# A change to a kernel

A Trainium2 kernel in raw Bass. Each change is traced through the code before it is run; then its result is given, and at the end why.

## The inputs

From the reference program:

~~~python
D_MODEL = 1024
BATCH = 1
SEQ = 256
DEPTH = 4
DEC_BATCH = 8
DEC_SEQ = 1
PAST_LEN = 256
PAGE_SIZE = 128
N_MIXERS = 3
N_RET_LAYERS = (DEPTH + 2) // 3
N_POOL_LAYERS = (DEPTH + 1) // 3
N_ATT_LAYERS = DEPTH // 3
RET_HEADS = 4
RET_DK = D_MODEL // RET_HEADS
RET_DV = 2 * D_MODEL // RET_HEADS
RET_CHUNK = 128
RET_IN = 2 * RET_HEADS * RET_DK + 2 * RET_HEADS * RET_DV
POOL_WINDOWS = (2, 4, 8, 16)
POOL_GROUPS = len(POOL_WINDOWS)
POOL_GW = D_MODEL // POOL_GROUPS
POOL_PREV = max(POOL_WINDOWS) - 1
ATT_GROUPS = ((128, 1), (512, 4), (2048, 16))
ATT_HEADS = 16
ATT_DH = D_MODEL // ATT_HEADS
ATT_IN = len(ATT_GROUPS) * 3 * ATT_HEADS * ATT_DH
FFN_HIDDEN = ((8 * D_MODEL + 3 * 256 - 1) // (3 * 256)) * 256
NORM_EPS = 1e-6
GN_EPS = 1e-5
NEG_INF = -1e30
kernel_name = 'hybrid_retention_pool_dilated_decoder_step'
_drawn_inputs = setup_inputs
def setup_inputs(seed: int = 0) -> dict:
    key = jax.random.key(seed)
    ks = jax.random.split(key, 16)
    d = D_MODEL
    def nrm(k, shape, scale=1.0):
        return jax.random.normal(k, shape, jnp.float32) * scale
    wb = [min(w, PAST_LEN) for (w, _) in ATT_GROUPS]
    return {
        'x_prompt': nrm(ks[0], (BATCH, SEQ, d)),
        'x_sample': nrm(ks[1], (DEC_BATCH, DEC_SEQ, d)),
        'state_ret': nrm(ks[2], (N_RET_LAYERS, DEC_BATCH, RET_HEADS, RET_DK, RET_DV)),
        'state_pool': nrm(ks[3], (N_POOL_LAYERS, DEC_BATCH, POOL_PREV, d)),
        'cache_kv_g0': nrm(ks[4], (N_ATT_LAYERS, DEC_BATCH, wb[0], 2, ATT_HEADS, ATT_DH)),
        'cache_kv_g1': nrm(ks[5], (N_ATT_LAYERS, DEC_BATCH, wb[1], 2, ATT_HEADS, ATT_DH)),
        'cache_kv_g2': nrm(ks[6], (N_ATT_LAYERS, DEC_BATCH, wb[2], 2, ATT_HEADS, ATT_DH)),
        'norm_gains': 1.0 + nrm(ks[7], (DEPTH, 4, d), 0.05),
        'w_in_ret': nrm(ks[8], (N_RET_LAYERS, d, RET_IN), d ** -0.5),
        'w_out_ret': nrm(ks[9], (N_RET_LAYERS, RET_HEADS * RET_DV, d), (RET_HEADS * RET_DV) ** -0.5),
        'w_grp_pool': nrm(ks[10], (N_POOL_LAYERS, POOL_GROUPS, POOL_GW, POOL_GW), POOL_GW ** -0.5),
        'scale_pool': 1.0 + nrm(ks[11], (N_POOL_LAYERS, d), 0.1),
        'w_in_attn': nrm(ks[12], (N_ATT_LAYERS, d, ATT_IN), d ** -0.5),
        'w_out_attn': nrm(ks[13], (N_ATT_LAYERS, d, d), d ** -0.5),
        'w_ffn_in': nrm(ks[14], (DEPTH, d, 2 * FFN_HIDDEN), d ** -0.5),
        'w_ffn_out': nrm(ks[15], (DEPTH, FFN_HIDDEN, d), FFN_HIDDEN ** -0.5),
    }
def setup_inputs(seed=0):
    import zlib
    import numpy as np
    out = dict(_drawn_inputs(seed))
    spreads = {}
    factors = {}
    for name, (base, spread) in spreads.items():
        noise = np.random.default_rng([zlib.crc32(name.encode()), seed]).standard_normal(out[name].shape)
        drawn = base * np.exp(spread * noise) if base else spread * noise
        out[name] = __import__('jax').numpy.asarray(drawn.astype(out[name].dtype))
    for name, factor in factors.items():
        out[name] = (out[name] * factor).astype(out[name].dtype)
    return out
~~~

## The kernel

This version passes the check below. Parts that the changes do not touch are left out, as marked.

~~~python
from contextlib import ExitStack
import numpy as np
import concourse.bass as bass
from concourse import mybir
F32 = mybir.dt.float32
F32R = mybir.dt.float32r
ALU = mybir.AluOpType
ACT = mybir.ActivationFunctionType
AX = mybir.AxisListType
P = 128
D = 1024
# ... lines 12 to 17 stand in the diff
KF = FFN // P
RH, RDK, RDV = 4, 256, 512
AH, ADH = 16, 64
# ... lines 21 to 25 left out
UC = 256
# ... lines 27 to 80 left out
def trunk(nc, io):
# ... lines 82 to 89 left out
    for sub in range(N_SUB):
# ... lines 91 to 127 left out
    for sub in range(N_SUB):
        end = where[sub + 1, "in"] if sub + 1 < N_SUB else NU
        whole = sub % 2 == 0 and sub // 2 % 3 == 0
        after = sub % 2 == 1 and sub // 2 % 3 == 0
# ... lines 132 to 139 left out
    for sub in range(N_SUB):
# ... lines 141 to 150 left out
    POOL_SUB, ATT_SUB = 2, 4
# ... lines 152 to 161 left out
    def sums_at(sub):
        return sub + 1 - (1 if sub > POOL_SUB else 0)
    ctx = ExitStack()
    with ctx:
        def sb(name, shape, dt=F32, stack=ctx):
            return stack.enter_context(nc.sbuf_tensor(name, shape, dt))
        def sem(name):
            return ctx.enter_context(nc.semaphore(name))
        acc = ctx.enter_context(nc.psum_tensor("acc", [P, 4, 512], F32))
        mix = ctx.enter_context(nc.psum_tensor("mix", [P, 4, 512], F32))
# ... lines 172 to 174 left out
        xT = sb("xT", [P, KD, T])
        y = sb("y", [P, KD, T])
        sq = sb("sq", [P, KD, T])
# ... lines 178 to 183 left out
        std = sb("std", [P, T])
        rstd_post = sb("rstd_post", [P, T])
        rstd_pre = sb("rstd_pre", [P, T])
        warm = sb("warm", [P, 1])
        ident, ones = tbase[:, 0:P], tbase[:, P:2 * P]
        eps_rms, eps_gn = tbase[:, 2 * P:2 * P + 1], tbase[:, 2 * P + 1:2 * P + 2]
# ... lines 190 to 215 left out
        with ExitStack() as s:
# ... lines 217 to 220 left out
            prev = sb("prev", [DECB * PREV, D], F32, s)
            prev_sum = sb("prev_sum", [P, KD, DECB], F32, s)
            tail = sb("tail", [P, KD, PREV + DECB], F32, s)
            pout = sb("pout", [PREV + DECB, D], F32, s)
# ... lines 225 to 235 left out
            qsel = sb("qsel", [P, 2, P], F32R, s)
        with ExitStack() as s:
# ... lines 238 to 243 stand in the diff
        DT_off = tret[:, RH * P:2 * RH * P].rearrange("p (h n) -> p h n", h=RH)
        zeta = tret[:, 2 * RH * P:2 * RH * P + 2 * RH]
        one_b = tret[:, 2 * RH * P + 2 * RH:RET_TAB]
        oT = y[:, :, :].rearrange("p (r v) t -> p r v t", r=2)
        gT = sq[:, :, :].rearrange("p (r v) t -> p r v t", r=2)
        gstd = std
        av = sq[:, 0:2, :]
        akrow = sq[:, 4:6, 0:UC]
        dprod = sq[:, 2:4, 0:UC]
        dP, dst = sq[0:32, 6, 0:UC], sq[0:32, 7, 2 * P:2 * P + 4]
        dS = sq[:, 7, 0:64].rearrange("p (x b h) -> p x b h", x=2, b=DECB)
        dPT = sq[:, 7, 64:128].rearrange("p (x n) -> p x n", x=2)
        nmax, lsum, rl = rstd_post[:, 0:4], rstd_post[:, 4:8], rstd_post[:, 8:12]
        nmax_part = rstd_post[:, 12:16].rearrange("p (b x) -> p b x", b=2)
        qstage = sq[:, 7, 132:180].rearrange("p (t r) -> p t r", t=2)
        sc = (sc0, sc1)
        TB = (tatt[:, 0:3 * P], tatt[:, 3 * P:6 * P])
        def blocks_at(n):
            r = {}
            for pair in range(8):
                at = 8 + 9 * (pair // 2) + 4 * (pair % 2)
                for block, (score, turn, value) in enumerate(((0, 1, 2), (1, 3, None), (2, 4, 5))):
# ... lines 266 to 280 left out
        def scores_in(i):
            late = (pair_at[ATT_SUB, "out"] + 1) % 2
            return mix[:, 2:4, 0:3 * P] if i <= 18 else acc[:, 2 * late:2 * late + 2, 0:3 * P]
# ... lines 284 to 286 left out
        hi_split, lo_by_dve, lo_by_pool = sem("hi_split"), sem("lo_by_dve"), sem("lo_by_pool")
        unit_done, half_done, acc_read = sem("unit_done"), sem("half_done"), sem("acc_read")
        init_turned, init_read = sem("init_turned"), sem("init_read")
# ... lines 290 to 296 stand in the diff
        h_hi_ready, h_lo_ready = sem("h_hi_ready"), sem("h_lo_ready")
        tab_ret, stack_zeroed = sem("tab_ret"), sem("stack_zeroed")
        st_landed = [sem(f"st_landed{i}") for i in range(ST)]
# ... lines 300 to 329 left out
            dpv_read = (sem("qb_done"), sem("qb_read"), sem("ds_ready"), sem("ds_turned"), sem("dmax_ready"),
                        sem("dp_exp"), sem("drl_ready"), sem("dp_ready"), sem("dpt_done"), sem("dpt_ready"), sem("dpv_done"),
                        sem("dpv_read"))
# ... lines 333 to 338 stand in the diff
            def cache_piece(quad, kv, g):
                buf, landed = ((kc, kc_in), (vc, vc_in))[kv]
                cols = slice(quad * UC, (quad + 1) * UC)
                if g == 0:
                    src = cache0[0].rearrange("b w t h e -> w b t (h e)")[:, :, kv, cols]
                    sp.dma_start(buf[:, :, 0, :], src).then_inc(landed, 16)
                elif g == 1:
                    src = cache1[0].rearrange("b (w s) t h e -> w b s t (h e)", s=4)[:, :, 0, kv, cols]
                    sp.dma_start(buf[0:64, :, 1, :], src).then_inc(landed, 16)
                else:
                    src = cache2[0].rearrange("b (w s) t h e -> w b s t (h e)", s=16)[:, :, 0, kv, cols]
                    sp.dma_start(buf[64:80, :, 1, :], src).then_inc(landed, 16)
            def att_rows(m):
                quad, g, kind = m // 9, m % 9 // 3, m % 3
                sp.wait_ge(row_evac, 2 * (m // 3) + kind)
                cols = slice(quad * UC, (quad + 1) * UC)
                if kind == 2:
                    out = kv_p[g][0, 0].rearrange("w t h e -> w t (h e)")[:, 1, cols]
                    src = avrow[:, quad % 2, g]
                    if g == 0:
                        src = src[:, 1, :]
                    else:
                        out = out.rearrange("(c p) n -> p c n", p=P)
                    sp.dma_start(out, src).then_inc(row_stored[quad % 2], 16)
                sout = kv_s[g][0, :, 0].rearrange("b t h e -> b t (h e)")[:, kind - 1, cols]
                sp.dma_start(sout, srow[:, g, kind - 1, :]).then_inc(srow_stored[quad % 2], 16)
            sp.dma_start(x_rows[:, :, 0:D // 2], x_half[:, :, 0:D // 2]).then_inc(in_x, 16)
# ... lines 366 to 393 left out
            for half in range(2):
                cols = slice(512 * half, 512 * half + 512)
                sp.wait_ge(fin_by_act, 2 * half + 2)
                sp.dma_start(y_sample.rearrange("b s d -> (b s) d")[:, cols], srows_out[:, cols]).then_inc(stored, 16)
                sp.wait_ge(fin_by_dve, half + 1)
                sp.dma_start(y_prompt[0].rearrange("(c p) d -> p c d", p=P)[:, :, cols], rows_out[:, :, cols])\
# ... lines 400 to 402 left out
        def _(act):
            A = nc.scalar.activation
            def hi(u):
# ... lines 406 to 410 left out
                A(w_hi[:, u % SPL, 0:size[u]], raw[:, u % RAW, 0:size[u]], ACT.Copy).then_inc(hi_split, 1)
            def pre_norm(sub):
                kind = 0 if sub % 2 == 0 else 2
                for j in range(4):
                    for k in (2 * j, 2 * j + 1):
                        act.wait_ge(x_new, x_at(sub, k))
                        A(g_hi[:, k, :], xT[:, k, :], ACT.Copy,
                          scale=gains[:, k, 4 * (sub // 2) + kind:4 * (sub // 2) + kind + 1])\
                            .then_inc(g_hi_ready, 1)
                    act.wait_ge(x_new, x_at(sub, 2 * j + 1))
                    A(sq[:, 2 * j:2 * j + 2, :], xT[:, 2 * j:2 * j + 2, :], ACT.Square).then_inc(x_squared, 1)
                hi(where[sub, "in"] + 2)
                if sub == POOL_SUB:
# ... lines 424 to 430 stand in the diff
                    column = 17 if sub == POOL_SUB else 4 * (sub // 2) + kind
                    ins = A(y[:, k, :], y[:, k, :], ACT.Copy, scale=gains[:, k, column:column + 1])
                ins.then_inc(y_gained, 1)
            def post_square(sub, p):
                pair = pair_at[sub, "out"] + p
                if p < 3:
                    act.wait_ge(acc_read, pair + 1)
                    A(sq[:, 2 * p:2 * p + 2, :], y[:, 2 * p:2 * p + 2, :], ACT.Square).then_inc(y_squared, 1)
                    act.wait_ge(y_squared, 5 * sub + p + 1)
                    post_gain(sub, p)
                else:
                    for t in range(2):
                        if t == 0:
                            act.wait_ge(half_done, sums_at(sub))
                        else:
                            act.wait_ge(unit_done, out_end(sub))
                        A(sq[:, 6 + t, :], acc[:, 2 * (pair % 2) + t, 0:T], ACT.Square).then_inc(y_squared, 1)
            def root_table():
# ... lines 449 to 455 stand in the diff
            act.dma_start(few_rows[DECB:DECB + 16, :], gains_d.rearrange("l g d -> (l g) d")).then_inc(in_x, 16)
            act.dma_start(few_rows[DECB + 16:DECB + 17, :], scale_pool).then_inc(in_x, 16)
            act.dma_start(few_rows[0:DECB, :], x_sample.rearrange("b s d -> (b s) d")).then_inc(in_x, 16)
            act.dma_start(x_rows[:, :, D // 2:D], x_half[:, :, D // 2:D]).then_inc(in_rest, 16)
            def first_norm():
                for k in range(KD):
                    act.wait_ge(init_read, k + 1)
                    A(g_hi[:, k, :], xT[:, k, :], ACT.Copy, scale=gains[:, k, 0:1]).then_inc(g_hi_ready, 1)
# ... lines 464 to 466 left out
                for j in range(4):
                    A(sq[:, 2 * j:2 * j + 2, :], xT[:, 2 * j:2 * j + 2, :], ACT.Square).then_inc(x_squared, 1)
                hi(2)
                act.wait_ge(stat, 1)
                A(std[:], mix[:, 0, 0:T], ACT.Sqrt, bias=eps_rms, scale=1.0 / D).then_inc(std_ready, 1)
            def ret_mixer(sub):
# ... lines 473 to 488 left out
                def scale_to(end):
                    for n in range(grown[0], min(end, 32)):
                        g = 32 * r + n
                        act.wait_ge(st_landed[g % ST], 16 * (g // ST + 1))
                        A(st[:, g % ST], st[:, g % ST], ACT.Copy, scale=GAMMA[n // 8]).then_inc(st_scaled, 1)
# ... lines 494 to 499 left out
                def sample_rows(gh):
                    act.wait_ge(qs_done, 8 * (gh + 1))
                    A(o_rows[:], mix[:, 0, 0:P], ACT.Copy, scale=1.0 / 16).then_inc(o_rows_ready, 1)
                def sample_out(gh, par):
                    act.wait_ge(os_turned, gh + 1)
                    A(oT[:, par, :, SEQ:T], mix[:, 0, P:2 * P].rearrange("p (v r) -> p v r", v=4)[:, :, 0:DECB],
                      ACT.Copy).then_inc(os_ready, 1)
                def gn_square(h, late=False):
                    cols = gn_cols(h, late)
                    act.wait_ge(gn_cent, 5 * r + h + late + 1)
                    A(gsq[:, :, cols], oT[:, h % 2, :, cols], ACT.Square).then_inc(gn_sq, 1)
                def gn_sqrt(h, late=False):
                    cols = gn_cols(h, late)
# ... lines 513 to 515 left out
                def ro_split(h, late=False):
                    cols = gn_cols(h, late)
                    act.wait_ge(gn_out, 5 * r + h + late + 1)
                    A(ro_hi[:, 4 * h:4 * h + 4, cols], oT[:, h % 2, :, cols], ACT.Copy).then_inc(ro_hi_ready, 1)
# ... lines 520 to 523 left out
                for h in range(RH):
# ... lines 525 to 527 left out
                    for s in range(4):
# ... lines 529 to 539 left out
                        if s == 3:
                            if h == 0:
                                act.wait_ge(tab_ret, 16 * (r + 1))
                                A(sel[:], one_b, ACT.Copy).then_inc(sel_ready, 1)
# ... lines 544 to 551 left out
                            for c in range(2):
                                ins = A(kz[:, c], mix[:, 1, c * RDK:(c + 1) * RDK], ACT.Copy,
                                        scale=zeta[:, 2 * h + c:2 * h + c + 1])
# ... lines 555 to 569 left out
                    A(v_stack[0:8, :], mix[0:DECB, 2, :], ACT.Copy).then_inc(v_stack_hi, 1)
# ... lines 571 to 577 left out
                    for c in range(2):
                        act.wait_ge(o_done, 2 * gh + c + 1)
                        A(oT[:, par, :, c * P:(c + 1) * P],
                          mix[:, 1 - c, :].rearrange("p (v n) -> p v n", v=4), ACT.Copy).then_inc(o_ready, 1)
# ... lines 582 to 620 left out
            def ffn(sub):
# ... lines 622 to 624 left out
                for j in range(KF // 2):
# ... lines 626 to 631 left out
                    if sub == POOL_SUB - 1 and j == 7:
                        act.wait_ge(prev_summed, 1)
                        for g, w in enumerate(WINDOWS):
                            ins = A(prev_hi[:, 2 * g:2 * g + 2, :], prev_sum[:, 2 * g:2 * g + 2, :], ACT.Copy,
                                    scale=1.0 / w)
# ... lines 637 to 652 left out
                    A(h_hi[:, 2 * j:2 * j + 2, :], hid[:, j % 2], ACT.Copy).then_inc(h_hi_ready, 1)
# ... lines 654 to 662 left out
            def pool_mixer(sub):
                for g in range(4):
                    act.wait_ge(pooled, g + 1)
                    for k in (2 * g, 2 * g + 1):
                        ins = A(sq[:, k, :], y[:, k, :], ACT.Square, scale=gains[:, k, 16:17])
                        if k % 2 or g == 3:
                            ins.then_inc(y_squared, 1)
                    if g < 3:
                        act.wait_ge(y_squared, 5 * sub + g + 1)
# ... lines 672 to 675 left out
            def att_mixer(sub):
# ... lines 677 to 680 left out
                def row_out(n):
# ... lines 682 to 694 left out
                    A(srow[:, g, kv, :], mix[0:DECB, 3, 0:UC], ACT.Copy).then_inc(row_evac, 1)
# ... lines 696 to 699 left out
                    cols = slice(quad * UC, (quad + 1) * UC)
                    out = kv_p[g][0, 0].rearrange("w t h e -> w t (h e)")[:, 0, cols]
                    if g == 0:
                        src = dst[:, 1, :]
                    else:
                        out, src = out.rearrange("(c p) n -> p c n", p=P), dst
                    act.dma_start(out, src).then_inc(kv_stored, 16)
# ... lines 707 to 723 left out
                def turned_out(j):
                    act.wait_ge(pt_done, j + 1)
                    A(block_of(j), mix[:, 0:2, 0:3 * P], ACT.Copy).then_inc(pt_ready, 1)
                def decode(quad, s):
                    if s == 0:
                        act.wait_ge(qr_turned, quad + 1)
                        A(qs[0:3 * DECB, :], mix[0:3 * DECB, 2, 0:UC], ACT.Copy).then_inc(qs_hi, 1)
                    if s <= 3:
# ... lines 732 to 735 left out
                        A(qsel[:].rearrange("p b (j r) -> p (b j) r", j=8),
                          tatt[:, at:at + 16].unsqueeze(2).broadcast_to([P, 16, 16]), ACT.Copy).then_inc(qsel_ready, 1)
# ... lines 738 to 741 left out
                def decode_scaled(quad, s):
                    if s == 5:
                        act.wait_ge(drl_ready, quad + 1)
                        A(dP, dP, ACT.Copy, scale=dst[:, 2:3]).then_inc(dp_ready, 1)
# ... lines 746 to 755 left out
                def ao_hi(k):
                    A(g_hi[:, k, :], y[:, k, :], ACT.Copy).then_inc(ao_hi_ready, 1)
# ... lines 758 to 814 left out
            for sub in range(N_SUB):
# ... lines 816 to 821 left out
                elif sub == POOL_SUB:
                    pool_mixer(sub)
                elif sub == ATT_SUB:
                    att_mixer(sub)
                else:
                    ret_mixer(sub)
# ... lines 828 to 834 stand in the diff
        def _(dve):
            TT, TS, STT = nc.vector.tensor_tensor, nc.vector.tensor_scalar, nc.vector.scalar_tensor_tensor
            steps = [0]
            def mark(ins):
                steps[0] += 1
                ins.then_inc(dve_step, 1)
                return steps[0]
            def link(ins):
                dve.wait_ge(dve_step, mark(ins))
            def wide(ap, n):
                return ap.unsqueeze(1).broadcast_to([ap.shape[0], n, ap.shape[-1]])
            def lo(u):
# ... lines 847 to 849 left out
                TT(w_lo[:, u % SPL, 0:size[u]], raw[:, u % RAW, 0:size[u]],
                   w_hi[:, u % SPL, 0:size[u]].bitcast(F32), ALU.subtract).then_inc(lo_by_dve, 1)
            def pair_bank(pair):
                return acc[:, 2 * (pair % 2):2 * (pair % 2) + 2, 0:T]
            def g_rest(sub, k):
# ... lines 855 to 858 left out
                STT(g_lo[:, k, :], xT[:, k, :],
                    gains[:, k, 4 * (sub // 2) + kind:4 * (sub // 2) + kind + 1],
                    g_hi[:, k, :].bitcast(F32), ALU.mult, ALU.subtract).then_inc(g_lo_ready, 1)
            def pre_sum(sub):
                if sub == POOL_SUB:
                    return
                dve.wait_ge(x_squared, 4 * sub + 2)
                link(TT(sq[:, 0:2, :], sq[:, 0:2, :], sq[:, 2:4, :], ALU.add))
            def pre_rest(sub):
                if sub != POOL_SUB:
                    dve.wait_ge(x_squared, 4 * sub + 3)
                    TT(sq[:, 0:2, :], sq[:, 0:2, :], sq[:, 4:6, :], ALU.add).then_inc(pre_summed, 1)
                if sub == 0:
                    lo(1)
                dve.wait_ge(std_ready, 2 * sub + 1)
                link(nc.vector.reciprocal(rstd_pre[:], std[:]))
            def post_evac(sub, p, u):
                if p == 3:
                    dve.wait_ge(y_squared, 5 * sub + 3)
                    TT(sq[:, 0:2, :], sq[:, 0:2, :], sq[:, 4:6, :], ALU.add).then_inc(post_summed, 1)
# ... lines 879 to 881 left out
                if p == 3:
                    for t in range(2):
                        dve.wait_ge(y_squared, 5 * sub + 4 + t)
                        ins = nc.vector.tensor_copy(y[:, 6 + t, :], acc[:, 2 * (pair % 2) + t, 0:T])
                    ins.then_inc(acc_read, 1)
                else:
                    src = mix[:, 2:4, 0:T] if p == 2 and sub in ret_subs else pair_bank(pair)
                    nc.vector.tensor_copy(y[:, 2 * p:2 * p + 2, :], src).then_inc(acc_read, 1)
                if p == 2:
                    dve.wait_ge(y_squared, 5 * sub + 2)
# ... lines 892 to 903 stand in the diff
                scaled(0, 1)
                added(0, 1)
                scaled(1, 2)
# ... lines 907 to 924 left out
            for k in range(KD):
                dve.wait_ge(init_turned, k + 1)
                nc.vector.tensor_copy(gains[:, k, 0:17], mix[:, k % 4, T:T + 17])
                nc.vector.tensor_copy(xT[:, k, :], mix[:, k % 4, 0:T]).then_inc(init_read, 1)
# ... lines 929 to 931 left out
            dve.wait_ge(init_read, KD)
            for k in range(2, KD):
# ... lines 934 to 937 left out
            def ret_mixer(sub):
# ... lines 939 to 948 left out
                def gn_first(h):
                    o, cols = oT[:, h % 2], gn_cols(h)
# ... lines 951 to 953 left out
                    TT(gsq[:, 0:2, cols], o[:, 0:2, cols], o[:, 2:4, cols], ALU.add).then_inc(gn_sum, 1)
                def gn_center(h, late=False):
                    cols = gn_cols(h, late)
                    o = oT[:, h % 2, :, cols]
                    dve.wait_ge(gn_mu, 5 * r + h + late + 1)
                    STT(o, wide(mix[:, h // 3, cols], 4), -1.0 / RDV, o, ALU.mult, ALU.add).then_inc(gn_cent, 1)
                def gn_inverse(h, late=False):
                    cols = gn_cols(h, late)
                    dve.wait_ge(gn_std, 5 * r + h + late + 1)
                    link(nc.vector.reciprocal(grstd[:, cols], gstd[:, cols]))
                def gn_last(h, late=False):
                    cols = gn_cols(h, late)
# ... lines 966 to 968 left out
                    TT(o, o, gT[:, h % 2, :, cols], ALU.mult).then_inc(gn_out, 1)
                for h in range(RH):
                    gh, par = RH * r + h, h % 2
                    ub, pb = u0 + 6 * h, pair_at[sub, "in"] + 6 * h
                    def evac(s):
                        dst = (rq[:, par], rk[:], rv[:, 0], rv[:, 1], gT[:, par, 0:2, :], gT[:, par, 2:4, :])[s]
                        dve.wait_ge(unit_done, ub + s + 1)
                        TT(dst, pair_bank(pb + s), wide(rstd_pre[:], 2), ALU.mult).then_inc(acc_read, 1)
# ... lines 977 to 1045 left out
            def ffn(sub):
                lay = sub // 2
                u0, uo, p0 = where[sub, "in"], where[sub, "out"], pair_at[sub, "in"]
                for j in range(KF // 2):
# ... lines 1050 to 1057 left out
                    TT(gate[:, j % 2], pair_bank(p0 + 2 * j), wide(rstd_pre[:], 2), ALU.mult).then_inc(acc_read, 1)
# ... lines 1059 to 1062 left out
                    TT(up[:], pair_bank(p0 + 2 * j + 1), wide(rstd_pre[:], 2), ALU.mult).then_inc(acc_read, 1)
# ... lines 1064 to 1067 left out
                    TT(hid[:, j % 2], up[:], silu_gate[:, j % 2], ALU.mult).then_inc(hid_ready, 1)
# ... lines 1069 to 1072 left out
            def pool_mixer(sub):
                u0, p0 = where[sub, "in"], pair_at[sub, "out"]
                def evac(g):
# ... lines 1076 to 1082 left out
                    STT(y[:, 2 * g:2 * g + 2, SEQ:T], pad[:, g % 2, :, 16 + SEQ:], 1.0 / w - 1.0,
                        banks[:, :, T:T + DECB], ALU.mult, ALU.add).then_inc(acc_read, 1)
                def window(g):
                    w = WINDOWS[g]
                    src = pad[:, g % 2]
                    if g:
                        dve.wait_ge(pooled, g)
                    for level in range(g + 1):
                        sh, dst = 2 ** level, lev[:, level % 2]
                        link(TT(dst[:, :, 16:], src[:, :, 16:16 + SEQ], src[:, :, 16 - sh:16 + SEQ - sh], ALU.add))
                        src = dst
                    link(TT(src[:, :, 16:32], src[:, :, 16:32], wide(tpool[:, g, :], 2), ALU.mult))
                    STT(y[:, 2 * g:2 * g + 2, 0:SEQ], src[:, :, 16:], 1.0 / w, pad[:, g % 2, :, 16:16 + SEQ],
                        ALU.mult, ALU.subtract).then_inc(pooled, 1)
# ... lines 1097 to 1107 left out
                TT(tail[:], tail[:], gains[:, :, 4 * (sub // 2):4 * (sub // 2) + 1]
                   .broadcast_to([P, KD, PREV + DECB]), ALU.mult).then_inc(tail_ready, 1)
                for j in (3, 4, 5):
                    lo(u0 + j)
            def att_mixer(sub):
# ... lines 1113 to 1120 left out
                def biased(j):
# ... lines 1122 to 1135 left out
                    if j % 3 == 2:
                        dve.wait_ge(half_max, 2 * (j // 3) + 2)
                        TT(nmax[:, 2:4], nmax_part[:, 0], nmax_part[:, 1], ALU.min).then_inc(max_ready, 1)
                def inverse(j):
                    e, at = rows_scored(j), 2 * (j % 3 > 0)
                    dve.wait_ge(p_exp, e + 1)
                    nc.vector.reciprocal(rl[:, at:at + 2], lsum[:, at:at + 2]).then_inc(rl_ready, 1)
# ... lines 1143 to 1174 left out
                def decode_end(q, s):
                    if s == 5:
                        dve.wait_ge(dp_exp, q + 1)
                        nc.vector.reciprocal(dst[:, 2:3], dst[:, 1:2]).then_inc(drl_ready, 1)
# ... lines 1179 to 1182 left out
                    if s == 8:
                        dve.wait_ge(dpv_done, 2 * q + 2)
                        for half in range(2):
                            a = 64 * half
                            src = mix[a:a + 64, 3, :].rearrange("p (g t j r) -> p g t j r", g=2, t=2, j=4)
# ... lines 1188 to 1192 left out
                def ao_lo(k):
                    dve.wait_ge(ao_hi_ready, k + 1)
                    TT(g_lo[:, k, :], y[:, k, :], g_hi[:, k, :].bitcast(F32), ALU.subtract).then_inc(ao_lo_ready, 1)
                for n in range(36):
# ... lines 1197 to 1207 left out
                    if kind == 0:
                        STT(aq[:, par, g], pair_bank(p0 + n), ADH ** -0.5, wide(rstd_pre[:], 2),
                            ALU.mult, ALU.mult).then_inc(acc_read, 1)
                    else:
                        TT(ak[:, par, g] if kind == 1 else av, pair_bank(p0 + n),
                           wide(rstd_pre[:], 2), ALU.mult).then_inc(acc_read, 1)
# ... lines 1214 to 1241 left out
            for sub in range(N_SUB):
                if sub % 2:
                    ffn(sub)
                elif sub == POOL_SUB:
# ... lines 1246 to 1248 left out
                else:
                    ret_mixer(sub)
# ... lines 1251 to 1257 stand in the diff
            TT = nc.gpsimd.tensor_tensor
            def lo(u):
# ... lines 1260 to 1262 left out
                TT(w_lo[:, u % SPL, 0:size[u]], raw[:, u % RAW, 0:size[u]],
                   w_hi[:, u % SPL, 0:size[u]].bitcast(F32), ALU.subtract).then_inc(lo_by_pool, 1)
            def ret_mixer(sub):
# ... lines 1266 to 1271 left out
                def ro_lo_part(h):
                    cols = gn_cols(h)
                    pool.wait_ge(ro_hi_ready, 5 * r + h + 1)
                    TT(ro_lo[:, 4 * h:4 * h + 4, cols], oT[:, h % 2, :, cols],
                       ro_hi[:, 4 * h:4 * h + 4, cols].bitcast(F32), ALU.subtract).then_inc(ro_lo_ready, 1)
# ... lines 1277 to 1331 left out
        def _(pe):
            MM, TR = nc.tensor.matmul, nc.tensor.transpose
            def proj(u, pair, x_hi, x_lo, ks, first=True, last=True, ready=None, at=0,
                     done=1, between=(), banks=None):
# ... lines 1336 to 1362 left out
                if done:
                    ins.then_inc(unit_done, done)
            def proj_two(sub):
# ... lines 1366 to 1374 left out
                def with_hi(i, k):
                    for out, wh, wl in halves(i, k):
                        MM(out, wh, g_hi[:, k, :], start=(k == 0), stop=False)
                    if k == 0:
                        pe.wait_ge(lo_by_pool if on_pool[u + i] else lo_by_dve, lo_count[u + i])
                    for out, wh, wl in halves(i, k):
                        MM(out, wl, g_hi[:, k, :], start=False, stop=False)
                def with_lo(i, k):
                    for out, wh, wl in halves(i, k):
                        ins = MM(out, wh, g_lo[:, k, :], start=False, stop=(k == KD - 1))
                    if k == KD - 1:
                        ins.then_inc(unit_done, 1)
                for k in range(KD):
# ... lines 1388 to 1391 left out
                    if k < KD - 1:
# ... lines 1393 to 1395 left out
                    if k == KD - 1:
                        with_hi(1, k)
                    with_lo(1, k)
            def proj_last(u, pair, x_hi, x_lo, ks, first):
# ... lines 1400 to 1403 left out
                for t in range(2):
                    out = acc[:, 2 * (pair % 2) + t, 0:T]
                    for k in range(len(ks)):
                        wh = w_hi[:, u % SPL, k * UC + t * P:k * UC + t * P + P]
                        MM(out, wh, x_hi[:, ks[k], :], start=first and k == 0, stop=False)
                        MM(out, wh, x_lo[:, ks[k], :], start=False, stop=False)
                    for k in range(len(ks)):
# ... lines 1411 to 1436 stand in the diff
                MM(mix[:, 3, 0:P], ident, ones, start=True, stop=True)
            pe.wait_ge(in_x, 64)
            for k in range(KD):
# ... lines 1440 to 1443 left out
                cols = slice(k * P, (k + 1) * P)
                for c in range(2):
                    TR(mix[:, k % 4, c * P:(c + 1) * P], x_rows[:, c, cols], ident)
                TR(mix[:, k % 4, SEQ:T + 17], few_rows[:, cols], ident[0:DECB + 17, 0:DECB + 17])\
                    .then_inc(init_turned, 1)
            def proj_first():
                for u in range(2):
                    pe.wait_ge(hi_split, u + 1)
                    for k in range(KD):
                        pe.wait_ge(g_lo_ready, k + 1)
                        for t in range(2):
                            out, wh = acc[:, 2 * u + t, 0:T], w_hi[:, u, k * UC + t * P:k * UC + t * P + P]
                            MM(out, wh, g_hi[:, k, :], start=(k == 0), stop=False)
                            MM(out, wh, g_lo[:, k, :], start=False, stop=False)
                pre_stat(0)
                for u in range(2):
                    pe.wait_ge(lo_by_pool if on_pool[u] else lo_by_dve, lo_count[u])
                    for t in range(2):
                        for k in range(KD):
                            ins = MM(acc[:, 2 * u + t, 0:T], w_lo[:, u, k * UC + t * P:k * UC + t * P + P],
                                     g_hi[:, k, :], start=False, stop=(k == KD - 1))
                    ins.then_inc(unit_done, 1)
            def ret_mixer(sub):
# ... lines 1467 to 1492 left out
                def turn_samples(gh):
                    pe.wait_ge(o_rows_ready, gh + 1)
                    TR(mix[:, 0, P:2 * P], o_rows[:], ident).then_inc(os_turned, 1)
# ... lines 1496 to 1499 left out
                def gn_sum_of(h, late, src, signal):
                    cols = gn_cols(h, late)
# ... lines 1502 to 1504 left out
                    ins.then_inc(signal, 1)
# ... lines 1506 to 1610 left out
            def ffn(sub):
# ... lines 1612 to 1615 left out
                for j in range(2, KF):
                    if sub == POOL_SUB - 1 and j == 9:
                        pe.wait_ge(prev_in, 16)
                        n = DECB * PREV
                        for k in range(KD):
                            ins = TR(mix[:, 1 + k // 4, (k % 4) * n:(k % 4 + 1) * n], prev[:, k * P:(k + 1) * P],
                                     ident[0:n, 0:n])
                        ins.then_inc(prev_turned, 1)
                    proj(u0 + j, p0 + j, g_hi, g_lo, KK)
                for p in range(4):
                    for j, (a, b) in enumerate(FO_K):
# ... lines 1627 to 1631 left out
            def pool_mixer(sub):
                u0, p0 = where[sub, "in"], pair_at[sub, "out"]
                def group(g):
# ... lines 1635 to 1637 left out
                    for k in range(2):
                        pe.wait_ge(g_lo_ready, gbase(sub) + 2 * g + k + 1)
                        for t in range(2):
                            out = acc[:, 2 * (pair % 2) + t, 0:width]
                            wh = w_hi[:, u % SPL, k * UC + t * P:k * UC + t * P + P]
                            MM(out, wh, g_hi_all[:, 2 * g + k, :], start=(k == 0), stop=False)
                            MM(out, wh, g_lo_all[:, 2 * g + k, :], start=False, stop=False)
                    pe.wait_ge(lo_by_pool if on_pool[u] else lo_by_dve, lo_count[u])
                    for k in range(2):
                        for t in range(2):
                            ins = MM(acc[:, 2 * (pair % 2) + t, 0:width],
                                     w_lo[:, u % SPL, k * UC + t * P:k * UC + t * P + P], g_hi_all[:, 2 * g + k, :],
                                     start=False, stop=(k == 1))
                    ins.then_inc(unit_done, 1)
# ... lines 1652 to 1658 stand in the diff
                u0, p0 = where[sub, "in"], pair_at[sub, "in"]
                uo, po = where[sub, "out"], pair_at[sub, "out"]
                turned, scored, valued = [0], [0], [0]
# ... lines 1662 to 1677 left out
                def turn_rows(m):
                    quad, g, kind = m // 9, m % 9 // 3, m % 3
                    src = ak[:, quad % 2, g] if kind == 1 else av
                    pe.wait_ge(acc_read, p0 + m + 1)
                    banks_free()
                    for t in range(2):
                        for c in range(2):
                            TR(mix[:, 2, c * UC + t * P:c * UC + (t + 1) * P], src[:, t, c * P:(c + 1) * P], ident)
                        ins = TR(mix[0:DECB, 3, t * P:(t + 1) * P], src[:, t, SEQ:T], ident)
# ... lines 1687 to 1799 left out
                def out_part(p, ks, last=False):
# ... lines 1801 to 1804 left out
                    for k in ks:
# ... lines 1806 to 1811 left out
                        for t in range(2):
                            at = k * UC + t * P
                            ins = MM(acc[:, 2 * (pair % 2) + t, 0:T], w_lo[:, u % SPL, at:at + P], g_hi[:, k, :],
                                     start=False, stop=(k == KD - 1))
# ... lines 1816 to 1842 left out
            for sub in range(N_SUB):
                if sub % 2:
                    ffn(sub)
                elif sub == POOL_SUB:
                    pool_mixer(sub)
                elif sub == ATT_SUB:
                    att_mixer(sub)
# ... lines 1850 to 1856 stand in the diff
                    kk = 4 * half + k
# ... lines 1858 to 1864 stand in the diff
                            ins.then_inc(fin_turned, 1)
_INS = ["x_prompt", "x_sample", "state_ret", "state_pool", "cache_kv_g0", "cache_kv_g1", "cache_kv_g2",
        "norm_gains", "w_in_ret", "w_out_ret", "w_grp_pool", "scale_pool", "w_in_attn", "w_out_attn",
        "w_ffn_in", "w_ffn_out"]
_OUTS = [(1, SEQ, D), (DECB, 1, D), (2, 1, RH, RDK, RDV), (2, DECB, RH, RDK, RDV), (1, 1, PREV, D),
         (1, DECB, PREV, D), (1, 1, 128, 2, AH, ADH), (1, DECB, 1, 2, AH, ADH), (1, 1, 256, 2, AH, ADH),
         (1, DECB, 1, 2, AH, ADH), (1, 1, 256, 2, AH, ADH), (1, DECB, 1, 2, AH, ADH)]
def kernel(**inputs):
# ... lines 1873 to 1881 left out
    for i, shape in enumerate(_OUTS):
# ... lines 1883 to 1886 left out
~~~

## The check

Each version is built for the chip and then run in the instruction-level simulator with its race detector on. The run must end, and the outputs must be finite and agree with the reference within bounds. A version can fail by a data race, a semaphore race, a deadlock, NaN or inf, wrong values, a read of memory that it has not written, or a refusal by the build. The simulator fills memory that was never written with NaN and refuses most reads of bytes that still belong to an earlier tile.

## Change 1, to the kernel above

~~~diff
--- before.py
+++ after.py
@@ -12,6 +12,7 @@
 SEQ = 256
 DECB = 8
 T = SEQ + DECB
+TH = T // 2
 KD = D // P
 DEPTH = 4
 FFN = 2816
@@ -238,6 +239,8 @@
             rows_out = sb("rows_out", [P, 2, D], F32, s)
             srows_out = sb("srows_out", [DECB, D], F32, s)
         x_rows = y[:, :, :].rearrange("p k t -> p (k t)")[:, 0:2 * D].rearrange("p (c d) -> p c d", c=2)
+        rstd_half = rstd_post[:, 0:TH]
+        rstd_wide = mix[:, 0, TH + 4:TH + 4 + T]
         few_rows = sq[:, :, :].rearrange("p k t -> p (k t)")[0:DECB + 17, 0:D]
         x_half = x_prompt[0].rearrange("(c p) d -> p c d", p=P)
         DT = tret[:, 0:RH * P].rearrange("p (h n) -> p h n", h=RH)
@@ -290,7 +293,8 @@
         dve_step = sem("dve_step")
         y_squared, y_gained, post_summed = sem("y_squared"), sem("y_gained"), sem("post_summed")
         ao_hi_ready, ao_lo_ready = sem("ao_hi_ready"), sem("ao_lo_ready")
-        stat, std_ready, rstd_ready = sem("stat"), sem("std_ready"), sem("rstd_ready")
+        stat, std_ready, rstd_halved, rstd_spread = (
+            sem("stat"), sem("std_ready"), sem("rstd_halved"), sem("rstd_spread"))
         x_new, g_hi_ready, g_lo_ready = sem("x_new"), sem("g_hi_ready"), sem("g_lo_ready")
         x_squared, pre_summed = sem("x_squared"), sem("pre_summed")
         silu_done, hid_ready = sem("silu_done"), sem("hid_ready")
@@ -333,6 +337,10 @@
         ds_summed, half_max = sem("ds_summed"), sem("half_max")
         fin_turned, fin_by_act, fin_by_dve, stored = (
             sem("fin_turned"), sem("fin_by_act"), sem("fin_by_dve"), sem("stored"))
+        def final_bank(half, c):
+            if half == 0:
+                return mix[:, 2 + c, :]
+            return acc[:, 2, :] if c else mix[:, 1, :]
         block = ctx.enter_context(nc.Block())
         @block.sync
         def _(sp):
@@ -424,7 +432,7 @@
                     hi(where[sub, "in"] + 3)
                     hi(where[sub, "in"] + 4)
                 act.wait_ge(stat, 2 * sub + 1)
-                A(std[:], mix[:, 0, 0:T], ACT.Sqrt, bias=eps_rms, scale=1.0 / D).then_inc(std_ready, 1)
+                A(std[:], mix[:, sub == POOL_SUB, 0:T], ACT.Sqrt, bias=eps_rms, scale=1.0 / D).then_inc(std_ready, 1)
             def post_gain(sub, p):
                 kind = 1 if sub % 2 == 0 else 3
                 for k in (2 * p, 2 * p + 1):
@@ -449,7 +457,7 @@
                 A(warm[:], eps_rms, ACT.Sqrt)
             def post_std(sub):
                 act.wait_ge(stat, 2 * sub + 2)
-                A(std[:], mix[:, 0, 0:T], ACT.Sqrt, bias=eps_rms, scale=1.0 / D).then_inc(std_ready, 1)
+                A(std[:, 0:TH], mix[:, 0, 0:TH], ACT.Sqrt, bias=eps_rms, scale=1.0 / D).then_inc(std_ready, 1)
                 act.wait_ge(acc_read, pair_at[sub, "out"] + 4)
                 post_gain(sub, 3)
             act.dma_start(tbase[:], t_base).then_inc(in_tab, 16)
@@ -828,7 +836,7 @@
             for half in range(2):
                 cols = slice(512 * half, 512 * half + 512)
                 act.wait_ge(fin_turned, 3 * half + 1)
-                A(rows_out[:, 0, cols], mix[:, half, :], ACT.Copy).then_inc(fin_by_act, 1)
+                A(rows_out[:, 0, cols], final_bank(half, 0), ACT.Copy).then_inc(fin_by_act, 1)
                 act.wait_ge(fin_turned, 3 * half + 3)
                 A(srows_out[:, cols], acc[0:DECB, half, :], ACT.Copy).then_inc(fin_by_act, 1)
         @block.vector
@@ -892,12 +900,13 @@
                     link(TT(sq[:, 0:2, :], sq[:, 0:2, :], sq[:, 2:4, :], ALU.add))
             def post_update(sub):
                 dve.wait_ge(std_ready, 2 * sub + 2)
-                link(nc.vector.reciprocal(rstd_post[:], std[:]))
+                nc.vector.reciprocal(rstd_half, std[:, 0:TH]).then_inc(rstd_halved, 1)
+                dve.wait_ge(rstd_spread, sub + 1)
                 nxt = sub + 1
                 done = {}
                 def scaled(a, b):
                     dve.wait_ge(y_gained, 4 * sub + a // 2 + 1)
-                    done[a] = mark(TT(y[:, a:b, :], y[:, a:b, :], wide(rstd_post[:], b - a), ALU.mult))
+                    done[a] = mark(TT(y[:, a:b, :], y[:, a:b, :], wide(rstd_wide, b - a), ALU.mult))
                 def added(a, b):
                     dve.wait_ge(dve_step, done[a])
                     TT(xT[:, a:b, :], xT[:, a:b, :], y[:, a:b, :], ALU.add).then_inc(x_new, 1)
@@ -1251,7 +1260,7 @@
                 post_update(sub)
             for half in range(2):
                 dve.wait_ge(fin_turned, 3 * half + 2)
-                nc.vector.tensor_copy(rows_out[:, 1, 512 * half:512 * half + 512], mix[:, 2 + half, :])\
+                nc.vector.tensor_copy(rows_out[:, 1, 512 * half:512 * half + 512], final_bank(half, 1))\
                     .then_inc(fin_by_dve, 1)
         @block.gpsimd
         def _(pool):
@@ -1411,26 +1420,40 @@
                         ins = MM(out, w_lo[:, u % SPL, k * UC + t * P:k * UC + t * P + P], x_hi[:, ks[k], :],
                                  start=False, stop=(k == len(ks) - 1))
                     ins.then_inc(unit_done if t else half_done, 1)
-            def column_sums(parts, signal):
+            def column_sums(parts, signal, bank=0):
                 for j, (src, wait) in enumerate(parts):
                     if wait:
                         pe.wait_ge(*wait)
-                    ins = MM(mix[:, 0, 0:T], ones, src, start=(j == 0), stop=(j == len(parts) - 1))
+                    ins = MM(mix[:, bank, 0:T], ones, src, start=(j == 0), stop=(j == len(parts) - 1))
                 ins.then_inc(signal, 1)
+            def half_sums(parts, signal):
+                for j, (src, wait) in enumerate(parts):
+                    if wait:
+                        pe.wait_ge(*wait)
+                    for x in range(2):
+                        ins = MM(mix[64 * x:64 * x + 64, 0, 0:TH], ones[:, 0:64], src[:, x * TH:(x + 1) * TH],
+                                 start=(j == 0), stop=(j == len(parts) - 1), tile_position=(0, 64 * x))
+                ins.then_inc(signal, 1)
+            def spread_rstd(sub):
+                pe.wait_ge(rstd_halved, sub + 1)
+                for x in range(2):
+                    ins = MM(rstd_wide[:, x * TH:(x + 1) * TH], ident[:, 64 * x:64 * x + 1].broadcast_to([P, P]),
+                             rstd_half, start=True, stop=True)
+                ins.then_inc(rstd_spread, 1)
             def pre_stat(sub):
                 column_sums([(sq[:, 0, :], (pre_summed, sums_at(sub))), (sq[:, 1, :], None),
                              (sq[:, 6, :], (x_squared, 4 * sub + 4)), (sq[:, 7, :], None)], stat)
             def post_stat(sub):
                 if sub == POOL_SUB:
-                    column_sums([(sq[:, k, :], (y_squared, 5 * sub + (1, 1, 2, 2, 3, 3, 4, 5)[k])) for k in range(KD)],
-                                stat)
+                    half_sums([(sq[:, k, :], (y_squared, 5 * sub + (1, 1, 2, 2, 3, 3, 4, 5)[k])) for k in range(KD)],
+                              stat)
                     pe.wait_ge(tail_ready, 1)
                     for k in range(KD):
                         ins = TR(mix[0:PREV + DECB, 2 + k // 4, (k % 4) * P:(k % 4 + 1) * P], tail[:, k, :], ident)
                     ins.then_inc(tail_turned, 1)
                     return
-                column_sums([(sq[:, 0, :], (post_summed, sums_at(sub))), (sq[:, 1, :], None),
-                             (sq[:, 6, :], (y_squared, 5 * sub + 4)), (sq[:, 7, :], (y_squared, 5 * sub + 5))], stat)
+                half_sums([(sq[:, 0, :], (post_summed, sums_at(sub))), (sq[:, 1, :], None),
+                           (sq[:, 6, :], (y_squared, 5 * sub + 4)), (sq[:, 7, :], (y_squared, 5 * sub + 5))], stat)
             KK = list(range(KD))
             pe.wait_ge(in_tab, 16)
             for j in range(4):
@@ -1652,7 +1675,7 @@
                 pe.wait_ge(prev_lo_ready, 1)
                 group(0)
                 group(1)
-                column_sums([(sq[:, k, :], (x_squared, 4 * sub + k // 2 + 1)) for k in range(KD)], stat)
+                column_sums([(sq[:, k, :], (x_squared, 4 * sub + k // 2 + 1)) for k in range(KD)], stat, bank=1)
                 group(2)
                 group(3)
             def att_mixer(sub):
@@ -1850,7 +1873,9 @@
                 else:
                     ret_mixer(sub)
                 post_stat(sub)
-                for j in range(14):
+                for j in range(15):
+                    if j == 6:
+                        spread_rstd(sub)
                     MM(mix[:, 1, 0:P], ident, ones, start=True, stop=True)
             for half in range(2):
                 for k in range(4):
@@ -1858,7 +1883,7 @@
                     pe.wait_ge(x_new, x_at(N_SUB, kk))
                     for c in range(3):
                         if c < 2:
-                            ins = TR(mix[:, 2 * c + half, k * P:(k + 1) * P], xT[:, kk, c * P:(c + 1) * P], ident)
+                            ins = TR(final_bank(half, c)[:, k * P:(k + 1) * P], xT[:, kk, c * P:(c + 1) * P], ident)
                         else:
                             ins = TR(acc[0:DECB, half, k * P:(k + 1) * P], xT[:, kk, SEQ:T], ident)
                         if k == 3:
~~~

### Trace

1. The diff, in order.
 - `TH = T // 2` = 132.
 - `rstd_half` = `rstd_post[:, 0:132]`; `rstd_wide` = `mix[:, 0, 136:400]`.
 - `rstd_ready` goes; `rstd_halved` and `rstd_spread` come.
 - `final_bank` maps (half, c) to mix 2, mix 3, mix 1, acc 2.
 - The pre-norm Sqrt reads mix bank 1 for the pool sub, else bank 0.
 - The post Sqrt covers columns 0:132 only.
 - The final ACT and DVE copies read `final_bank`.
 - `post_update` takes the reciprocal of 132 columns, waits on `rstd_spread`, and scales by `rstd_wide`.
 - PE gets `bank=` in `column_sums`, plus `half_sums` and `spread_rstd`; `post_stat` uses `half_sums`.
 - Pool column sums go to bank 1.
 - 15 filler matmuls with a spread before the seventh; final transposes go to `final_bank`.

2. Arithmetic of `half_sums`. T = 264, so x=0 takes columns 0..131 and x=1 takes 132..263. `ones[:, 0:64]` is [128, 64], the output is [64, 132], and partitions 0-63 get sums of the first half, 64-127 of the second. `tile_position=(0, 64 * x)` agrees with an output starting at partition 64x and operands starting at partition 0. Both are on quadrant boundaries.

3. Do the two interleaved groups clear one another? Order at j=0 is x=0 start, x=1 start; at j=1 both accumulate. The Trainium skill's PSUM page gives the clearing region as the bank times the quadrants written. x=0 writes quadrants 0-1 and x=1 writes 2-3, so the second start leaves the first group's bits alone. The increment sits on the last x=1 matmul. The TensorE page states that matmuls complete in program order, tiles included, so `stat` covers both halves.

4. Arithmetic of the spread. The stationary operand is column 64x of `ident` repeated 128 times, so out[m, n] = rstd_half[64x, n] for every m. Row 0 carries columns 0..131 and row 64 carries 132..263; they land at mix columns 136:268 and 268:400. `start=True` on the second clears bits of the first, but not data, and neither accumulates further. 400 is below 512, so one bank. The operands are F32 in SBUF, as `column_sums` has them. A zero-step stationary operand is a legal form of step/count pair as far as the access-pattern text goes; the Trainium skill does not say more.

5. Counts. `rstd_halved` rises once per sub, and PE waits for sub+1. `rstd_spread` rises once per sub on the second matmul, and DVE waits for sub+1. For sub 0: 1 and 1; sub 4: 5 and 5; sub 7: 8 and 8. One producer each, no ambiguity.

6. Can the loop close into a deadlock? PE finishes `post_stat` and six fillers before waiting on `rstd_halved`. That needs `std_ready` 2*sub+2, from ACT after `stat` 2*sub+2, already issued by PE. Outside the pool sub, DVE reaches `post_update` after `post_evac`, whose `y_squared` waits are served by ACT from results PE made earlier. In the pool sub, `tail_turned` is also incremented before the fillers. No cycle shows.

7. Same-engine hazards on DVE. The reciprocal lost its `link`. Its result is now read by PE after `rstd_halved`, and DVE reads only `rstd_wide` after `rstd_spread`. The next write of `rstd_half`, by the next reciprocal or by `nmax` in the attention sub, comes after DVE passed `rstd_spread`, so PE has finished reading. `mark` still counts only instructions that increment `dve_step`, so `done[a]` stays right. ACT's use of `lsum` in attention precedes its post Sqrt in ACT's strict FIFO, hence precedes the reciprocal.

8. Does the spread overwrite live data at columns 264:400 of bank 0, outside the old sum area? Retention ACT copies read all of `mix[:, 1 - c, :]`, and `turned_out` reads `mix[:, 0:2, 0:3 * P]`. All those ACT instructions precede `post_std` on ACT, and the spread follows `rstd_halved`, which follows `std_ready`. DVE reads precede the reciprocal on DVE. Both are closed by `pe.wait_ge(rstd_halved, sub + 1)`. ACT's own read of `mix[:, 0, 0:TH]` is covered by the same chain.

9. Bank collisions while DVE reads `rstd_wide` in mix bank 0. The fillers write bank 1. The next sub's `pre_stat` writes bank 0 only after `(pre_summed, sums_at(sub))`; DVE issues that sum after `post_update`, so all scalings are complete. Projection outputs shown go to acc, or, for the retention output pair p == 2, to mix 2 and 3.
 The pool sub differs: `column_sums` starts at k=0 on `x_squared` 4*2+1 = 9, which needs only x chunks 0 and 1, while DVE may still scale chunks 2..7 from bank 0. With `bank=1` that matmul goes elsewhere, and ACT reads the same bank through `mix[:, sub == POOL_SUB, 0:T]`. A Python bool is an int of value 1 or 0, so the bank matches.

10. Is bank 1 free in the pool sub? The sub 1 transposes of `prev` used banks 1 and 2; their DVE consumer raised `prev_summed`, ACT made `prev_hi`, and `pe.wait_ge(prev_lo_ready, 1)` precedes the groups. Sub 1 fillers are PE's own writes. Afterwards sub 2 fillers overwrite bank 1 only after `half_sums` waited on `y_squared` from ACT, which is issued after ACT's Sqrt of bank 1. That closes it. `half_sums` in bank 0 there waits on `y_squared` 11, raised after `pooled`, later than all sub 1 scalings on DVE.

11. Final transposes. With half 0, PE may begin when early x chunks exist, while DVE still scales later ones from mix 0. It writes mix 2, mix 3 and acc 0. Half 1 writes mix 1, acc 2 and acc 1. No target is mix 0. The readers follow: ACT at `fin_turned` 1 reads mix 2, DVE at 2 reads mix 3, ACT at 3 reads acc 0; for 4, 5, 6 they read mix 1, acc 2, acc 1. All six banks are distinct, so no transpose hits a bank being copied out. acc 2 may have held the last output pair; DVE copied it to `y` before the `x_new` that PE awaits.

12. Operand legality. The scaling takes `y` from SBUF and one PSUM tensor, within the one-PSUM-input rule. `wide` gives [128, n, 264] against `y[:, a:b, :]` of 264 columns. GpSimd touches none of this. Sqrt still reads 128 written partitions of 132 columns; `std` columns 132:264 are not read after the post Sqrt until the full pre Sqrt rewrites them.

13. Left out: any use of `rstd_ready` in unseen lines, and the total of semaphores (net one more). No printed line uses the old name.

14. Weighing. No fault found. The riskiest access is DVE's read of `rstd_wide` in mix bank 0 beside PE's next work. `pre_stat`'s wait on `pre_summed`, the pool's `bank=1` and `final_bank` close its three cases. Residual risk lies in the builder's handling of the broadcast stationary operand and the bool index. The forecast is that the version passes.

Verdict before the run: it passes the check (chance of passing: 83 in 100).

### Result

The version passed the check. It also gave the right result on a Trainium2 chip.

## Why change 1 passed

A near version failed with a data race:

~~~text
PsumBankConflict: PSUM bank conflict (core 0): PE WRITE(mix) and the earlier DVE READ(mix) both use PSUM bank 4, partitions 0-31, and nothing orders them: the earlier instruction is DVE instruction #1002 and engine PE is only synchronized with DVE instructions through #1001.
Prior Instruction I-5345 : DVE TensorTensor wait:S[y_gained]>=29 out=[dt.float32@y_set+264:[[2112, 128], [1, 264]]] in=[dt.float32@y_set+264:[[2112, 128], [1, 264]], dt.float32@mix_set+136:[[2048, 128], [1, 264]]] op=AluOpType.mult  update:S[dve_step]++1
[cut]
~~~

From that version to this one:

~~~diff
--- before.py
+++ after.py
@@ -338,4 +338,8 @@
         fin_turned, fin_by_act, fin_by_dve, stored = (
             sem("fin_turned"), sem("fin_by_act"), sem("fin_by_dve"), sem("stored"))
+        def final_bank(half, c):
+            if half == 0:
+                return mix[:, 2 + c, :]
+            return acc[:, 2, :] if c else mix[:, 1, :]
         block = ctx.enter_context(nc.Block())
         @block.sync
@@ -833,5 +837,5 @@
                 cols = slice(512 * half, 512 * half + 512)
                 act.wait_ge(fin_turned, 3 * half + 1)
-                A(rows_out[:, 0, cols], mix[:, half, :], ACT.Copy).then_inc(fin_by_act, 1)
+                A(rows_out[:, 0, cols], final_bank(half, 0), ACT.Copy).then_inc(fin_by_act, 1)
                 act.wait_ge(fin_turned, 3 * half + 3)
                 A(srows_out[:, cols], acc[0:DECB, half, :], ACT.Copy).then_inc(fin_by_act, 1)
@@ -1257,5 +1261,5 @@
             for half in range(2):
                 dve.wait_ge(fin_turned, 3 * half + 2)
-                nc.vector.tensor_copy(rows_out[:, 1, 512 * half:512 * half + 512], mix[:, 2 + half, :])\
+                nc.vector.tensor_copy(rows_out[:, 1, 512 * half:512 * half + 512], final_bank(half, 1))\
                     .then_inc(fin_by_dve, 1)
         @block.gpsimd
@@ -1880,5 +1884,5 @@
                     for c in range(3):
                         if c < 2:
-                            ins = TR(mix[:, 2 * c + half, k * P:(k + 1) * P], xT[:, kk, c * P:(c + 1) * P], ident)
+                            ins = TR(final_bank(half, c)[:, k * P:(k + 1) * P], xT[:, kk, c * P:(c + 1) * P], ident)
                         else:
                             ins = TR(acc[0:DECB, half, k * P:(k + 1) * P], xT[:, kk, SEQ:T], ident)
~~~

The change leaves the spread inverse root in PSUM: `rstd_wide = mix[:, 0, TH + 4:TH + 4 + T]`, columns 136 to 399 of mix bank 0. DVE reads it for every `scaled(a, b)`, while PE may go on as soon as `x_new` rises for the first chunk.

The tightest printed place is the end. PE's `pe.wait_ge(x_new, x_at(N_SUB, kk))` releases the final transposes chunk by chunk. In the near version the first went to `mix[:, 2 * c + half, ...]`, which is mix bank 0 at half 0, c 0.

The message shows DVE #1002, waiting for `y_gained` >= 29 = 4*7 + 1, reading `mix_set+136` for y chunk 1. PE was synchronized only through #1001, likely the `added(0, 1)` that raises `x_new`. The message does not name the PE instruction; it is likely the transpose of chunk 0. Its bank 4 is likely mix bank 0, behind four acc banks.

Here `final_bank` gives mix 2, mix 3, mix 1 and acc 2, and the sample rows use acc 0 and 1. No final transpose writes mix bank 0, and the ACT and DVE copies read through the same helper. The rule, that two engines on one bank and quadrant must be ordered, comes from the message and from the Trainium skill's PSUM page. In the pool sub, `bank=1` keeps the early sums off bank 0 likewise.

The trace in hindsight. Step 11 decided it: it found that PE may start the final transposes while DVE still scales, and that "No target is mix 0".

Step 9 is false in "DVE may still scale chunks 2..7": `group(1)` comes before the pool sums and waits on `g_lo_ready` for chunks 2 and 3, which DVE raises after it has scaled chunks 4 and 5, so only chunks 6 and 7 can remain.

Step 9 also rests "DVE issues that sum after `post_update`" on left-out lines. The printed `pre_rest` waits only for `x_squared` at `4 * sub + 3`, which covers chunks up to 5.

The pass settles the doubts on the broadcast stationary operand and the bool index for the build, and finds no race at `pre_stat`. The right result on the chip is a separate observation.

To carry over. When a value that was read from SBUF moves into a PSUM bank, list every PE write to that bank which can start on a partial signal such as the first chunk's `x_new`, and check that each is ordered after the last read or goes to another bank.
